# Conditioned attention and spatial-gating block followed by product-key expert retrieval

A Trainium2 kernel in raw Bass, and a series of changes to it. Each change is traced through the code, then its result is given.

The kernel streams weights through four slots of `ring`, runs the attention and gated-MLP part for 256 tokens, and then retrieves experts for 16 pairs of token tile and head. For each pair the tensor engine scores the keys, the vector engine picks 16 experts and the gpsimd engine gathers their rows, in two groups of eight, into `u_ring` and `v_ring`, which reuse the bytes of `ring`. The vector engine takes the dot products with `h_sb` in `dots`, the scalar engine turns them into the diagonal matrices `diag` in `weigh`, and the tensor engine adds the weighted rows (all but three of the last group's) into two PSUM banks per tile in `add_rows`. Counting semaphores order the engines: `dots_done` and `v_used` free the gathered rows and `diag_ready` and `v_in` release the matmuls. On the scalar, vector and tensor engines the first and last pairs are written out and most middle pairs run in `Fori` loops; the gpsimd engine's one `Fori` loop covers all pairs.

## The inputs

The reference program's inputs, by name, type and shape:

~~~text
x: float32 [1, 256, 1024]
c: float32 [1, 1024]
w_cond: float32 [1, 1024, 6144]
b_cond: float32 [1, 6144]
w_in: float32 [1, 1024, 4608]
w_attn_up: float32 [1, 512, 1024]
w_gmlp_up: float32 [1, 512, 1024]
w_out: float32 [1, 1024, 1024]
sgu_ln_g: float32 [1, 8, 64]
sgu_ln_b: float32 [1, 8, 64]
w_spatial: float32 [1, 8, 128, 128]
b_spatial: float32 [1, 8, 128]
ln1_g: float32 [1, 1024]
ln1_b: float32 [1, 1024]
w_peer_q: float32 [1, 1024, 2048]
peer_sub_keys: float32 [1, 8, 2, 128, 128]
peer_u: float32 [1, 16384, 1024]
peer_v: float32 [1, 16384, 1024]
ln2_g: float32 [1, 1024]
ln2_b: float32 [1, 1024]
~~~

## The kernel

This version passes the check below. Parts that the changes do not touch are left out, as marked.

~~~python
from contextlib import ExitStack
import concourse.bass as bass
from concourse import mybir
F32 = mybir.dt.float32
I32 = mybir.dt.int32
U32 = mybir.dt.uint32
ALU = mybir.AluOpType
ACT = mybir.ActivationFunctionType
AX_X = mybir.AxisListType.X
P = 128
SEQ = 256
D = 1024
TILES = SEQ // P
KC = D // P
HEADS = 8
HD = 64
WIDTH = HEADS * HD
WC = WIDTH // P
BLK = 512
SLOTS = 4
PAIRS = TILES * HEADS
NKEYS = 128
TOPK = 16
GROUP = 8
SHIFT, MASK = 4, TOPK - 1
ALPHA = 2.0 ** 0.25
EPS = 1e-5
LOWEST = -3.0e38
FAR = -1.0e30
STREAM = [("c", 0), ("c", 1), ("c", 2), ("c", 3), ("in", 0), ("in", 1), ("c", 4), ("in", 2), ("c", 5), ("c", 6),
          ("in", 3), ("c", 7), ("in", 4), ("c", 8), ("in", 5), ("c", 9), ("in", 6), ("c", 10), ("in", 7), ("c", 11),
          ("in", 8), ("ua", 0), ("ug", 0), ("o", 0), ("o", 1)]
SLOT = {b: n % SLOTS for n, b in enumerate(STREAM)}
TURN = {b: n // SLOTS for n, b in enumerate(STREAM)}
IN_Q, IN_K, IN_V, IN_GU, IN_GV, IN_GA, IN_GG = 0, 1, 2, 3, 4, 5, 7
PIECES = 18
TE_ROWS = {0: 2, 1: 2, 2: 2, 3: 1}
DVE_ROWS = (1, 3, 5)
PE_ROWS = tuple(e for e in range(GROUP) if e not in DVE_ROWS)
GT1, SH2, SC2, GT2 = range(4)
LN_G, LN_B = 0, 1
UROW, VROW, ROWS = 4, 12, 16
def build(nc, x, c, w_cond, b_cond, w_in, w_attn_up, w_gmlp_up, w_out, sgu_ln_g, sgu_ln_b,
          w_spatial, b_spatial, ln1_g, ln1_b, w_peer_q, peer_sub_keys, peer_u, peer_v, ln2_g, ln2_b, out):
    with ExitStack() as ctx:
        def sb(name, shape, dt=F32):
            return ctx.enter_context(nc.sbuf_tensor(name, shape, dt))
        def sem(name):
            return ctx.enter_context(nc.semaphore(name))
# ... lines 50 to 82 left out
        EARLY = 6
# ... lines 84 to 117 left out
        wts = small[:, 2854:2870].rearrange("p (a k) -> p a k", a=2)
        idx = small[:, 2870:2902].bitcast(U32)
        def row(first, e):
            r = (first + e) % ROWS
            return ring[:, r * D:(r + 1) * D]
        u_ring = [row(UROW, e) for e in range(GROUP)]
        v_ring = [row(VROW, e) for e in range(GROUP)]
        def slot(b):
            return ring[:, SLOT[b] * KC * BLK:(SLOT[b] + 1) * KC * BLK]
        bank = [ctx.enter_context(nc.psum_tensor(f"bank{i}", [P, BLK], F32)) for i in range(8)]
        PIECE_BANKS = (0, 1)
        SCORE_BANKS = (2, 3)
        TURN_BANK, GATE_BANK, ATTN_BANK, COND_BANK = 4, 5, 6, 7
        UP_BANKS = ((0, 1, 4, 5), (4, 5, 2, 3))
        OUT_BANKS = ((2, 3), (4, 5))
        XT_BANKS, HT_BANKS = (2, 3, 4, 5), (6, 7)
        WT_BANKS = (2, 3, 4, 5, 6, 2)
        Q_BANK, QT_BANK = 0, 1
        ACC_BANKS = ((2, 3), (4, 5))
        x_in = sem("x_in")
        c_in = sem("c_in")
        bcond_in = [sem(f"bcond_in{i}") for i in range(2)]
        keys_in = sem("keys_in")
        spat_in = sem("spat_in")
        sgu_in = sem("sgu_in")
# ... lines 143 to 162 left out
        cond_saved = sem("cond_saved")
        xT_ready = sem("xT_ready")
        mod1_ready = sem("mod1_ready")
        wT_ready = sem("wT_ready")
        wT_saved = sem("wT_saved")
        hT_saved_act = sem("hT_saved_act")
        hT_saved_dve = sem("hT_saved_dve")
        h2T_ready = sem("h2T_ready")
        h2T_saved = sem("h2T_saved")
        piece_ready = sem("piece_ready")
        piece_saved = sem("piece_saved")
        gvar_ready = sem("gvar_ready")
        gstd_ready = sem("gstd_ready")
        vv_ready = sem("vv_ready")
        scores_ready = sem("scores_ready")
        max_ready = sem("max_ready")
        exp_done = sem("exp_done")
        probs_ready = sem("probs_ready")
        turned = sem("turned")
# ... lines 182 to 198 left out
        idx_ready = sem("idx_ready")
        wexp_done = sem("wexp_done")
        rsum_ready = sem("rsum_ready")
        dots_done = sem("dots_done")
        gelu_done = sem("gelu_done")
        wts_ready = sem("wts_ready")
        diag_ready = sem("diag_ready")
        v_used = sem("v_used")
        out_ready = sem("out_ready")
        pool_turn = sem("pool_turn")
        dve_turn = sem("dve_turn")
        def hold(engine, turn, s, value):
            engine.wait_ge(s, value)
            engine.sem_inc(turn, 1)
        block = ctx.enter_context(nc.Block())
        @block.sync
        def _(sp):
            w_of = {
                "c": w_cond[0].rearrange("(p k) n -> p k n", k=KC),
                "in": w_in[0].rearrange("(k p) n -> p k n", p=P),
                "o": w_out[0].rearrange("(k p) n -> p k n", p=P),
            }
            up_of = {"ua": w_attn_up[0].rearrange("(k p) n -> p k n", p=P),
                     "ug": w_gmlp_up[0].rearrange("(k p) n -> p k n", p=P)}
            sp.dma_start(x_sb[:], x[0].rearrange("(t p) d -> p t d", p=P)).then_inc(x_in, 16)
            for n, b in enumerate(STREAM):
                kind, i = b
                if n >= SLOTS:
                    old, j = STREAM[n - SLOTS]
                    if old == "c":
                        sp.wait_ge(cacc_ready, j + 1)
                        if j in TE_ROWS:
                            sp.wait_ge(cond_sum, j + 1)
                    elif old == "in":
                        sp.wait_ge(piece_ready, 2 * j + 2)
                    else:
                        sp.wait_ge(up_ready, KC)
                if kind in up_of:
                    sp.dma_start(slot(b).rearrange("p (k n) -> p k n", k=WC), up_of[kind]).then_inc(w_arrived[SLOT[b]], 16)
                else:
                    dst, src = slot(b).rearrange("p (k n) -> p k n", k=KC), w_of[kind][:, :, i * BLK:(i + 1) * BLK]
                    if b in (("c", 2), ("c", 3)):
                        sp.dma_start(dst[:, 0:KC // 2, :], src[:, 0:KC // 2, :]).then_inc(c_first[i], 16)
                        dst, src = dst[:, KC // 2:KC, :], src[:, KC // 2:KC, :]
                    if b == ("in", 0):
                        sp.dma_start(dst[:, :, 0:SEQ], src[:, :, 0:SEQ]).then_inc(in0_first, 16)
                        dst, src = dst[:, :, SEQ:BLK], src[:, :, SEQ:BLK]
                    sp.dma_start(dst, src).then_inc(w_arrived[SLOT[b]], 16)
                if b == ("c", 4):
                    sp.dma_start(cond[:].rearrange("p a n -> p (a n)"),
                                 b_cond[0:1, 2 * D:6 * D].broadcast_to([P, 4 * D])).then_inc(bcond_in[1], 16)
                if b == ("c", 10):
                    sp.dma_start(ln1[:, LN_G, :], ln1_g[0:1, :].broadcast_to([P, D])).then_inc(ln1_in, 16)
                    sp.dma_start(ln1[:, LN_B, :], ln1_b[0:1, :].broadcast_to([P, D])).then_inc(ln1_in, 16)
            wq_of = w_peer_q[0].rearrange("(k p) n -> p k n", p=P)
            for h in range(HEADS):
                if h == 0:
                    sp.wait_ge(attn_ready, HEADS)
                    sp.wait_ge(gate_saved, 2)
                if h >= EARLY:
                    sp.wait_ge(merged, 4 * (h - EARLY + 1))
                sp.dma_start(wpq[:, h * KC * 256:(h + 1) * KC * 256].rearrange("p (k n) -> p k n", k=KC),
                             wq_of[:, :, h * 256:(h + 1) * 256]).then_inc(wpq_in[int(h >= EARLY)], 16)
            sp.wait_ge(cond_sum, 12)
            sp.dma_start(ln2[:, LN_G, :], ln2_g[0:1, :].broadcast_to([P, D])).then_inc(ln2_in, 16)
            sp.dma_start(ln2[:, LN_B, :], ln2_b[0:1, :].broadcast_to([P, D])).then_inc(ln2_in, 16)
            for t in range(TILES):
                for i in range(2):
                    sp.wait_ge(out_ready, 2 * t + i + 1)
                    cols = slice(i * BLK, (i + 1) * BLK)
                    sp.dma_start(out[0, t * P:(t + 1) * P, cols], h_sb[:, t, cols]).then_inc(out_stored, 16)
            sp.wait_ge(out_stored, 16 * 2 * TILES)
        @block.gpsimd
        def _(pool):
            nc.gpsimd.memset(ones[:], 1.0).then_inc(consts, 1)
            nc.gpsimd.memset(eps[:], EPS).then_inc(consts, 1)
            nc.gpsimd.memset(ident[:], 0.0).then_inc(consts, 1)
            nc.gpsimd.memset(zero_tile[:], 0.0).then_inc(consts, 1)
            nc.gpsimd.iota(iota_i[:, 0:P], pattern=[[1, P]], base=0, channel_multiplier=-1).then_inc(consts, 1)
            nc.gpsimd.iota(iota_i[:, P:3 * P], pattern=[[1, 2 * P]], base=-P, channel_multiplier=-1).then_inc(consts, 1)
            nc.gpsimd.iota(iota_i[:, 3 * P:3 * P + TOPK], pattern=[[1, TOPK]], base=0, channel_multiplier=0).then_inc(consts, 1)
            pool.wait_ge(consts, 7)
            nc.gpsimd.affine_select(out=ident[:], in_=ident[:], compare_op=ALU.not_equal, fill=1.0, base=0,
                                    pattern=[[-1, P]], channel_multiplier=1).then_inc(consts, 1)
            nc.gpsimd.tensor_copy(negdist, iota_i[:, 0:3 * P]).then_inc(consts, 1)
            nc.gpsimd.tensor_copy(iota16[:], iota_i[:, 3 * P:3 * P + TOPK]).then_inc(consts, 1)
            pool.wait_ge(consts, 10)
            nc.gpsimd.affine_select(out=negdist[:, 0:P], in_=negdist[:, 0:P], compare_op=ALU.is_ge, fill=FAR, base=0,
                                    pattern=[[-1, P]], channel_multiplier=1).then_inc(consts, 1)
            nc.gpsimd.affine_select(out=negdist[:, P:3 * P], in_=negdist[:, P:3 * P], compare_op=ALU.is_ge, fill=FAR,
                                    base=P, pattern=[[-1, 2 * P]], channel_multiplier=1).then_inc(consts, 1)
            pool.wait_ge(spat_in, 16)
            nc.gpsimd.affine_select(out=spat_nat, in_=spat_nat, compare_op=ALU.is_ge, fill=0.0, base=0,
                                    pattern=[[0, HEADS], [-1, P]], channel_multiplier=1).then_inc(spat_masked, 1)
            def gather_pair(i, a):
                p = 2 * i + a
                def gather(table, dst, e, k, landed):
                    nc.gpsimd.indirect_dma_start(
                        out=dst[e], out_offset=None, in_=table[0],
                        in_offset=bass.IndirectOffsetOnAxis(ap=idx[:, k:k + 1], axis=0)).then_inc(landed[e], 16)
                hold(pool, pool_turn, idx_ready, p + 1)
                for g in range(2):
                    n = 2 * p + g
                    first = a * TOPK + g * GROUP
                    hold(pool, pool_turn, dots_done, GROUP * n + GROUP)
                    for e in range(GROUP):
                        gather(peer_u, u_ring, e, first + e, u_in)
                    for e in range(GROUP):
                        if e % 2 == 0:
                            hold(pool, pool_turn, v_used, GROUP * n + e + 2)
                        gather(peer_v, v_ring, e, first + e, v_in)
            with pool.Fori(0, PAIRS // 2) as i:
                gather_pair(i, 0)
                gather_pair(i, 1)
        @block.scalar
        def _(act):
            act.dma_start(c_col[:, 0, :], c[0].rearrange("(p k) -> p k", k=KC)).then_inc(c_in, 16)
            act.dma_start(b1, b_cond[0, 0:2 * D].rearrange("(k n) -> k n", n=P)).then_inc(bcond_in[0], 16)
            act.wait_ge(c_in, 16)
            nc.scalar.activation(c_col[:, 1, :], c_col[:, 0, :], ACT.Tanh, scale=0.5).then_inc(silu_tanh, 1)
            def root(n):
                act.wait_ge(var_ready, n + 1)
                nc.scalar.activation(std[:, n, 0:1], moments[:, n, 1:2], ACT.Sqrt, bias=eps[:]).then_inc(std_ready, 1)
            act.wait_ge(consts, 2)
            root(0)
            root(1)
            def save_wT(n):
                act.wait_ge(wT_ready, n + 1)
                dst = spatT[:, 4 * n:4 * n + 4, :] if n < 2 else keysT[:, 4 * n - 8:4 * n - 4, :]
                nc.scalar.activation(dst.rearrange("p g t -> p (g t)"), bank[WT_BANKS[n]][:], ACT.Copy).then_inc(wT_saved, 1)
            act.wait_ge(xT_ready, 1)
            act.wait_ge(mod1_ready, 2)
            for r in (0, 2):
                for m in range(2):
                    k = 2 * r + m
                    nc.scalar.activation(hT[:, k, :], bank[XT_BANKS[r]][:, m * SEQ:(m + 1) * SEQ], ACT.Identity,
                                         scale=mod1[:, 1, k:k + 1], bias=mod1[:, 0, k:k + 1]).then_inc(hT_saved_act, 1)
            act.dma_start(spat_nat, w_spatial[0].rearrange("g t s -> t g s")).then_inc(spat_in, 16)
            act.dma_start(keys_nat, peer_sub_keys[0].rearrange("h c n d -> n (h c) d")).then_inc(keys_in, 16)
            for i in range(2):
                act.dma_start(b_spat[i * HD:(i + 1) * HD, :, :], b_spatial[0].rearrange("(c a) t -> a c t", a=2)[i:i + 1]
                              .broadcast_to([HD, WC, P])).then_inc(b_spat_in, 16)
            for i, v in enumerate((sgu_ln_g, sgu_ln_b)):
                act.dma_start(sgu_gb[:, i, :], v[0:1].rearrange("a g d -> a (g d)").broadcast_to([P, WIDTH])).then_inc(sgu_in, 16)
            def save_h2T(t):
                act.wait_ge(h2T_ready, t + 1)
                for r in range(2):
                    nc.scalar.activation(hT[:, 4 * r:4 * r + 4, t * P:(t + 1) * P],
                                         bank[HT_BANKS[r]][:].rearrange("p (k n) -> p k n", n=P), ACT.Copy).then_inc(h2T_saved, 1)
            def piece(n):
                b, half = n // 2, n % 2
                act.wait_ge(piece_ready, n + 1)
                src = bank[PIECE_BANKS[n % 2]][:]
                two = slice(2 * half, 2 * half + 2)
                if b == IN_Q:
                    ins = nc.scalar.activation(qT[:, two, :].rearrange("p c t -> p (c t)"), src, ACT.Copy, scale=HD ** -0.5)
                elif b == IN_K:
                    ins = nc.scalar.activation(kT[:, two, :].rearrange("p c t -> p (c t)"), src, ACT.Copy)
                elif b == IN_V:
                    ins = nc.scalar.activation(v_sb[:, half, :], src, ACT.Copy)
                elif b == IN_GU:
                    ins = nc.scalar.activation(uT[:, two, :].rearrange("p c t -> p (c t)"), src, ACT.Gelu)
                elif b == IN_GV:
                    ins = nc.scalar.activation(gv[:, half, :], src, ACT.Gelu)
                else:
                    which = int(b >= IN_GG)
                    first = 4 * (b - (IN_GG if which else IN_GA)) + 2 * half
                    ins = nc.scalar.activation(gates_v[:, :, first:first + 2, which, :],
                                               src.rearrange("p (c t n) -> p t c n", c=2, t=TILES), ACT.Tanh, scale=0.5)
                ins.then_inc(piece_saved, 1)
            for n in range(2 * IN_GA):
# ... lines 370 to 373 left out
                if n == 5:
                    for m in range(2, 6):
                        save_wT(m)
            act.wait_ge(gvar_ready, 1)
            nc.scalar.activation(gst[:, 2, :], gst[:, 1, :], ACT.Sqrt, bias=eps[:], scale=1.0 / HD).then_inc(gstd_ready, 1)
            for j in range(HEADS + 2):
                if j < HEADS:
                    for t in range(TILES):
                        act.wait_ge(max_ready, 2 * j + t + 1)
                        cols = slice(0, P) if t == 0 else slice(P, 3 * P)
                        nc.scalar.activation(probs[:, j % 2, cols], probs[:, j % 2, cols], ACT.Exp, bias=amax[:, j, t:t + 1],
# ... lines 385 to 387 left out
                if 1 <= j <= HEADS:
                    act.wait_ge(turned, j)
                    if j >= 3:
                        act.wait_ge(attn_ready, j - 2)
                    nc.scalar.activation(probsT[:, (j - 1) % 2, :], bank[TURN_BANK][:, 0:3 * P], ACT.Copy).then_inc(turned_saved, 1)
                if j == HEADS:
                    piece(PIECES - 1)
                if j >= 3 and j % 2 == 1:
                    m = (j - 3) // 2
                    act.wait_ge(attn_ready, 2 * m + 2)
                    nc.scalar.activation(attnT[:, m, :], bank[ATTN_BANK][:, (m % 2) * SEQ:(m % 2 + 1) * SEQ],
                                         ACT.Copy).then_inc(attn_saved, 1)
            def save_scores(p):
                if not (isinstance(p, int) and p == 0):
                    act.wait_ge(q_ready, p)
                    nc.scalar.activation(q_tok, bank[Q_BANK][:, 0:256], ACT.Copy).then_inc(q_saved, 1)
                act.wait_ge(qT_ready, p + 1)
                nc.scalar.activation(qTs.rearrange("p c t -> p (c t)"), bank[QT_BANK][:, 0:256], ACT.Copy).then_inc(qT_saved, 1)
                act.wait_ge(s_ready, p + 1)
                nc.scalar.activation(sc, bank[QT_BANK][:, 256:512], ACT.Copy).then_inc(s_saved, 1)
            def softmax_exp(p, a):
                act.wait_ge(best_ready, p + 1)
                nc.scalar.activation(expv[:, a, :], best, ACT.Exp, bias=nbest[:, a:a + 1],
                                     accum_out=esum[:, a:a + 1]).then_inc(wexp_done, 1)
            def weigh(i, a, following=True):
                p = 2 * i + a
                if following:
                    save_scores(p + 1)
                for g in range(2):
                    n = 2 * p + g
                    act.wait_ge(dots_done, GROUP * n + 2 * GROUP)
                    nc.scalar.activation(gcol[:, g, :], acol[:, g, :], ACT.Gelu).then_inc(gelu_done, 1)
                    act.wait_ge(wts_ready, n + 1)
                    for e in PE_ROWS if (following, g) == (False, 1) else range(GROUP):
                        if e % 2 == 0:
                            act.wait_ge(v_used, GROUP * n + e + 2)
                        nc.scalar.activation(diag[:, e, :], ident[:], ACT.Copy, scale=wts[:, g, e:e + 1]).then_inc(diag_ready, 1)
                    if g == 0 and following:
                        softmax_exp(p + 1, 1 - a)
            root(2)
            root(3)
            save_h2T(0)
            save_scores(0)
            softmax_exp(0, 0)
            weigh(0, 0)
            root(4)
            root(5)
            weigh(0, 1)
            save_h2T(1)
            with act.Fori(1, PAIRS // 2 - 1) as i:
                weigh(i, 0)
                weigh(i, 1)
            root(6)
            weigh(PAIRS // 2 - 1, 0)
            weigh(PAIRS // 2 - 1, 1, following=False)
            root(7)
        @block.vector
        def _(dve):
            steps = [0]
            def link(ins):
                steps[0] += 1
                ins.then_inc(dve_step, 1)
                dve.wait_ge(dve_step, steps[0])
            V = nc.vector
# ... lines 452 to 459 left out
            def normalise(n, dst, src):
                dve.wait_ge(std_ready, n + 1)
                link(V.reciprocal(std[:, n, 1:2], std[:, n, 0:1]))
                return V.tensor_scalar(dst, src, moments[:, n, 0:1], std[:, n, 1:2], ALU.subtract, ALU.mult)
# ... lines 464 to 470 left out
            for t in range(TILES):
                normalise(t, h_sb[:, t, :], x_sb[:, t, :]).then_inc(xn_done, 1)
            def cond_block(n):
                b = ("c", n)
# ... lines 475 to 492 left out
            def cond_save(n):
# ... lines 494 to 499 left out
                V.scalar_tensor_tensor(out=part, in0=bank[COND_BANK][:], scalar=one, in1=part,
                                       op0=ALU.add, op1=ALU.add).then_inc(cond_saved, 1)
            for n in range(4):
                cond_block(n)
            dve.wait_ge(cond_sum, 4)
            V.tensor_copy(mod1[:, 0, :], bank[COND_BANK][:, 0:KC]).then_inc(mod1_ready, 1)
            V.tensor_scalar(mod1[:, 1, :], bank[COND_BANK][:, KC:2 * KC], 1.0, None, ALU.add).then_inc(mod1_ready, 1)
            dve.wait_ge(mod1_ready, 2)
            dve.wait_ge(xT_ready, 1)
            for r in (1, 3):
                for m in range(2):
                    k = 2 * r + m
                    V.tensor_scalar(hT[:, k, :], bank[XT_BANKS[r]][:, m * SEQ:(m + 1) * SEQ], mod1[:, 1, k:k + 1],
                                    mod1[:, 0, k:k + 1], ALU.mult, ALU.add).then_inc(hT_saved_dve, 1)
            for n in range(4, 9):
                cond_block(n)
# ... lines 516 to 518 left out
            def wide(v):
                return v.unsqueeze(2).broadcast_to([P, 2 * HEADS, HD])
# ... lines 521 to 536 left out
            def save_gate(r):
# ... lines 538 to 544 left out
                link(V.tensor_tensor(gate.rearrange("p (c t n) -> p c t n", c=2, t=TILES),
                                     bank[GATE_BANK][:].rearrange("p (c t n) -> p c t n", c=2, t=TILES),
                                     b_spat[:, 2 * r:2 * r + 2, :].unsqueeze(2).broadcast_to([P, 2, TILES, P]), ALU.add))
                V.tensor_tensor(part, part, gate, ALU.mult).then_inc(gate_saved, 1)
            dve.wait_ge(consts, 12)
            for j in range(HEADS):
# ... lines 551 to 556 left out
                for t in range(TILES):
                    cols = slice(0, P) if t == 0 else slice(P, 3 * P)
                    V.tensor_reduce(amax[:, j, t:t + 1], pj[:, cols], AX_X, ALU.max, negate=True).then_inc(max_ready, 1)
                dve.wait_ge(exp_done, 2 * j + 2)
                link(V.reciprocal(asum[:, 1, j, :], asum[:, 0, j, :]))
                for t in range(TILES):
                    cols = slice(0, P) if t == 0 else slice(P, 3 * P)
                    V.tensor_scalar(pj[:, cols], pj[:, cols], asum[:, 1, j, t:t + 1], None, ALU.mult).then_inc(probs_ready, 1)
                if j in (0, 2, 4):
                    cond_block(9 + j // 2)
# ... lines 567 to 571 left out
            def merge(t):
                tmp = scratch[:, 0:BLK]
                for r in range(KC // 2):
# ... lines 575 to 582 left out
                    V.tensor_tensor(hT[:, 2 * r:2 * r + 2, t * P:(t + 1) * P], halves[:, :, 0, :], halves[:, :, 1, :],
                                    ALU.add).then_inc(merged, 1)
            dve.wait_ge(piece_saved, PIECES)
            merge(0)
            def residual(n, t, banks, gate, halve, dst, ready, counts, base=None):
                for i in range(2):
                    cols = slice(i * BLK, (i + 1) * BLK)
# ... lines 590 to 599 left out
            def centre(n, dst, src, g):
                dve.wait_ge(var_ready, n + 1)
                link(V.scalar_tensor_tensor(out=dst, in0=src, scalar=moments[:, n, 0:1], in1=g,
                                            op0=ALU.subtract, op1=ALU.mult))
                dve.wait_ge(std_ready, n + 1)
                link(V.reciprocal(std[:, n, 1:2], std[:, n, 0:1]))
            def scale_shift(n, dst, src, b, i):
                cols = slice(i * BLK, (i + 1) * BLK)
                return V.scalar_tensor_tensor(out=dst[:, cols], in0=src[:, cols], scalar=std[:, n, 1:2], in1=b[:, cols],
                                              op0=ALU.mult, op1=ALU.add)
            TOPK_STEPS = 23
            class Steps:
                def __init__(self, p, n):
                    self.p, self.n = p, n
                def __call__(self, *many):
                    for ins in many:
                        self.n += 1
                        ins.then_inc(topk_step, 1)
                    hold(dve, dve_turn, topk_step, self.p * TOPK_STEPS + self.n)
            HALF_STEPS = 11
            def topk_halves(p):
                step = Steps(p, 0)
                hold(dve, dve_turn, s_saved, p + 1)
                half = [slice(0, NKEYS), slice(NKEYS, 2 * NKEYS)]
                hi8 = [slice(0, 8), slice(TOPK, TOPK + 8)]
                lo8 = [slice(8, TOPK), slice(TOPK + 8, 2 * TOPK)]
                step(*[V.max(top[:, hi8[c]], sc[:, half[c]]) for c in range(2)])
                step(*[V.match_replace(sr[:, half[c]], top[:, hi8[c]], sc[:, half[c]], LOWEST) for c in range(2)],
                     *[V.max_index(topi[:, hi8[c]], top[:, hi8[c]], sc[:, half[c]]) for c in range(2)])
                step(*[V.max(top[:, lo8[c]], sr[:, half[c]]) for c in range(2)])
                step(*[V.max_index(topi[:, lo8[c]], top[:, lo8[c]], sr[:, half[c]]) for c in range(2)],
                     V.tensor_tensor(cand.rearrange("p (i j) -> p i j", i=TOPK),
                                     top[:, 0:TOPK].unsqueeze(2).broadcast_to([P, TOPK, TOPK]),
                                     top[:, TOPK:2 * TOPK].unsqueeze(1).broadcast_to([P, TOPK, TOPK]), ALU.add))
                assert step.n == HALF_STEPS, step.n
            def topk_sums(p, a):
                step = Steps(p, HALF_STEPS)
                step(V.max(best[:, 0:8], cand))
                step(V.match_replace(candr, best[:, 0:8], cand, LOWEST),
                     V.max_index(pos[:, 0:8], best[:, 0:8], cand),
                     V.tensor_scalar(nbest[:, a:a + 1], best[:, 0:1], -1.0, None, ALU.mult))
                V.max(best[:, 8:TOPK], candr).then_inc(best_ready, 1)
                hold(dve, dve_turn, best_ready, p + 1)
                step(V.max_index(pos[:, 8:TOPK], best[:, 8:TOPK], candr),
                     V.tensor_copy(topf, topi))
                step(V.tensor_scalar(hilo[:, 0:TOPK], pos, SHIFT, None, ALU.logical_shift_right),
                     V.tensor_scalar(hilo[:, TOPK:2 * TOPK], pos, MASK, None, ALU.bitwise_and))
                step(V.tensor_copy(hilof, hilo))
                oh = onehot.rearrange("p (m i) -> p m i", i=TOPK)
                oh4 = onehot.rearrange("p (c k i) -> p c k i", c=2, k=TOPK)
                step(V.tensor_tensor(oh, hilof.unsqueeze(2).broadcast_to([P, 2 * TOPK, TOPK]),
                                     iota16[:].unsqueeze(1).broadcast_to([P, 2 * TOPK, TOPK]), ALU.is_equal))
                step(V.tensor_tensor(oh4, oh4, topf.rearrange("p (c i) -> p c i", c=2).unsqueeze(2)
                                     .broadcast_to([P, 2, TOPK, TOPK]), ALU.mult))
                step(V.tensor_reduce(sel, oh, AX_X, ALU.add))
                assert step.n == TOPK_STEPS, step.n
                if not (isinstance(p, int) and p == 0):
                    hold(dve, dve_turn, v_used, p * TOPK - TOPK + GROUP)
                V.scalar_tensor_tensor(out=idx[:, a * TOPK:(a + 1) * TOPK], in0=sel[:, 0:TOPK], scalar=float(NKEYS),
                                       in1=sel[:, TOPK:2 * TOPK], op0=ALU.mult, op1=ALU.add).then_inc(idx_ready, 1)
            def weights(p, a, g):
                if g == 0:
                    dve.wait_ge(wexp_done, p + 1)
                    V.reciprocal(rsum[:, a:a + 1], esum[:, a:a + 1]).then_inc(rsum_ready, 1)
                dve.wait_ge(rsum_ready, p + 1)
                dve.wait_ge(gelu_done, 2 * p + g + 1)
                V.scalar_tensor_tensor(out=wts[:, g, :], in0=gcol[:, g, :], scalar=rsum[:, a:a + 1],
                                       in1=expv[:, a, g * GROUP:(g + 1) * GROUP], op0=ALU.mult, op1=ALU.mult).then_inc(wts_ready, 1)
            def dots(i, a, t, following=True):
                p = 2 * i + a
                for g in range(2):
                    for e in range(GROUP):
                        dve.wait_ge(u_in[e], 16 * (2 * p + g + 1))
                        V.tensor_tensor_reduce(u_ring[e], u_ring[e], h_sb[:, t, :], 1.0, 0.0, ALU.mult, ALU.add,
                                               acol[:, g, e:e + 1]).then_inc(dots_done, 1)
                    if g == 0 and following:
                        topk_halves(p + 1)
                    weights(p, a, g)
                    if g == 0 and following:
                        topk_sums(p + 1, 1 - a)
            def norm_and_modulate(t):
                n = 2 + 2 * t
                ht, xt = h_sb[:, t, :], x_sb[:, t, :]
                residual(n, t, OUT_BANKS[t], GT1, 0.5, ht, o_ready, (2 * t + 1, 2 * t + 2))
                centre(n, ht, ht, ln1[:, LN_G, :])
                for i in range(2):
                    link(scale_shift(n, xt, ht, ln1[:, LN_B, :], i))
                    link(V.bn_stats(stats[:, n + 1, i, :], xt[:, i * BLK:(i + 1) * BLK]))
                V.bn_aggr(moments[:, n + 1, :], stats[:, n + 1, :, :].rearrange("p a b -> p (a b)")).then_inc(var_ready, 1)
                centre(n + 1, ht, xt, cond[:, SC2, :])
                for i in range(2):
                    scale_shift(n + 1, ht, ht, cond[:, SH2, :], i).then_inc(h2_ready, 1)
            def own_rows():
                n, t = 2 * PAIRS - 1, TILES - 1
                base = u_ring[0]
                dve.wait_ge(wts_ready, n + 1)
                dve.wait_ge(dots_done, GROUP * (n + 2))
                for e in DVE_ROWS:
                    dve.wait_ge(v_in[e], 16 * (n + 1))
# ... lines 699 to 705 left out
                return base
            def finish(t, base=None):
                n, ht = 6 + t, h_sb[:, t, :]
                if t == 0:
# ... lines 710 to 715 left out
                    scale_shift(n, ht, ht, ln2[:, LN_B, :], i).then_inc(out_ready, 1)
            dve.wait_ge(ln1_in, 32)
            dve.wait_ge(cond_saved, 8)
            norm_and_modulate(0)
            dve.wait_ge(h2_ready, 2)
            merge(1)
            dve.sem_inc(dots_done, GROUP)
            topk_halves(0)
            topk_sums(0, 0)
            dots(0, 0, 0)
            norm_and_modulate(1)
            dots(0, 1, 0)
            with dve.Fori(1, HEADS // 2) as i:
                dots(i, 0, 0)
                dots(i, 1, 0)
            dve.wait_ge(h2_ready, 2 * TILES)
            with dve.Fori(HEADS // 2, PAIRS // 2 - 1) as i:
                dots(i, 0, 1)
                dots(i, 1, 1)
            dve.wait_ge(ln2_in, 32)
            finish(0)
            dots(PAIRS // 2 - 1, 0, 1)
            dots(PAIRS // 2 - 1, 1, 1, following=False)
            finish(1, own_rows())
        @block.tensor
        def _(pe):
            T = nc.tensor
# ... lines 743 to 768 left out
            def cond_total(n):
                pe.wait_ge(cacc_ready, n + 1)
                if n > 4:
                    pe.wait_ge(cond_saved, n - 4)
                T.matmul(bank[COND_BANK][:], ones[:], cacc[:, n % 2, :], start=True, stop=True).then_inc(cond_sum, 1)
            def turn_weights(n):
                if n == 5:
                    pe.wait_ge(wT_saved, 1)
                for g in range(4):
                    src = spat_nat[:, 4 * n + g, :] if n < 2 else keys_nat[:, 4 * n - 8 + g, :]
                    last = T.transpose(bank[WT_BANKS[n]][:, g * P:(g + 1) * P], src, ident[:])
                last.then_inc(wT_ready, 1)
            def arrived(b):
                pe.wait_ge(w_arrived[SLOT[b]], 16 * (TURN[b] + 1))
            def piece(n, parts=(0, 1)):
                b, half = n // 2, n % 2
                w = slot(("in", b)).rearrange("p (k n) -> p k n", k=KC)
                if n == 0:
                    pe.wait_ge(in0_first, 16)
                elif half == 0 or n == 1:
                    arrived(("in", b))
                if n >= 2 and 0 in parts:
                    pe.wait_ge(piece_saved, n - 1)
                dst = bank[PIECE_BANKS[n % 2]]
                if b in (IN_V, IN_GV):
                    for k in range(KC):
                        last = T.matmul(dst[:], hT[:, k, half * P:(half + 1) * P], w[:, k, :], start=(k == 0), stop=(k == KC - 1))
                else:
                    for m in parts:
                        col = (2 * half + m) * P
                        for i, k in enumerate(HT_ORDER):
                            if (n, m) == (0, 0):
                                pe.wait_ge(hT_saved_dve if k // 2 % 2 else hT_saved_act, i // 2 + 1)
                            last = T.matmul(dst[:, m * SEQ:(m + 1) * SEQ], w[:, k, col:col + P], hT[:, k, :],
                                            start=(i == 0), stop=(i == KC - 1))
                if 1 in parts:
                    last.then_inc(piece_ready, 1)
            HT_ORDER = (0, 2, 1, 3, 4, 6, 5, 7)
# ... lines 807 to 829 left out
            def turn(j):
                pe.wait_ge(probs_ready, 2 * j + 2)
                if j:
                    pe.wait_ge(turned_saved, j)
                for m in range(3):
                    last = T.transpose(bank[TURN_BANK][:, m * P:(m + 1) * P], probs[:, j % 2, m * P:(m + 1) * P], ident[:])
                last.then_inc(turned, 1)
            def attend(j):
# ... lines 838 to 846 left out
                T.matmul(dst[rows, col + P:col + SEQ], vh[0], pt[:, P:2 * P], start=True, stop=False)
                T.matmul(dst[rows, col + P:col + SEQ], vh[1], pt[:, 2 * P:3 * P], start=False, stop=True).then_inc(attn_ready, 1)
            def spatial(r):
                if r == 0:
# ... lines 851 to 900 left out
                        if m == 0 and k % 2 == 0:
                            pe.wait_ge(merged, KC // 2 * t + k // 2 + 1)
                        last = T.matmul(bank[OUT_BANKS[t][m]][:], hT[:, k, t * P:(t + 1) * P], w[:, k, :],
                                        start=(k == 0), stop=(k == KC - 1))
                    last.then_inc(o_ready, 1)
            def transpose_h(t):
                for k in range(KC):
                    if k % (KC // 2) == 0:
                        pe.wait_ge(h2_ready, 2 * t + k // (KC // 2) + 1)
                    last = T.transpose(bank[HT_BANKS[k // 4]][:, k % 4 * P:(k % 4 + 1) * P], h_sb[:, t, k * P:(k + 1) * P], ident[:])
                last.then_inc(h2T_ready, 1)
            def retrieve(p, t, filler=None):
                h = p - HEADS * t
                if isinstance(p, int) and p == 0:
                    for m in range(2):
                        for k in range(KC):
                            last = T.matmul(bank[QT_BANK][:, m * P:(m + 1) * P], wpq[:, k * 256 + m * P:k * 256 + (m + 1) * P],
                                            hT[:, k, t * P:(t + 1) * P], start=(k == 0), stop=(k == KC - 1))
                else:
                    for k in range(KC):
                        last = T.matmul(bank[Q_BANK][:, 0:256], hT[:, k, t * P:(t + 1) * P],
                                        wpq[:, bass.ds((h * KC + k) * 256, 256)], start=(k == 0), stop=(k == KC - 1))
                    last.then_inc(q_ready, 1)
                    pe.wait_ge(q_saved, p)
                    for m in range(2):
                        last = T.transpose(bank[QT_BANK][:, m * P:(m + 1) * P], q_tok[:, m * P:(m + 1) * P], ident[:])
                last.then_inc(qT_ready, 1)
                if filler is not None:
                    filler()
                pe.wait_ge(qT_saved, p + 1)
                for m in range(2):
                    last = T.matmul(bank[QT_BANK][:, (2 + m) * P:(3 + m) * P], qTs[:, m, :],
                                    keysT[:].rearrange("p m n -> p (m n)")[:, bass.ds((2 * h + m) * NKEYS, NKEYS)],
                                    start=True, stop=True)
                last.then_inc(s_ready, 1)
            def clear(t):
                for m in range(2):
                    last = T.matmul(bank[ACC_BANKS[t][m]][:, 0:BLK], zeros, h_sb[:, t, m * BLK:(m + 1) * BLK], start=True,
                                    stop=False, skip_group_check=True)
                return last
            def add_rows(i, a, t, following=None):
                p = 2 * i + a
                if following is not None:
                    pe.wait_ge(s_saved, p + 1)
                    retrieve(p + 1, following)
                for g in range(2):
                    n = 2 * p + g
                    rows = PE_ROWS if (following, g) == (None, 1) else range(GROUP)
                    for i, e in enumerate(rows):
                        pe.wait_ge(v_in[e], 16 * (n + 1))
                        pe.wait_ge(diag_ready, GROUP * n + i + 1)
                        end = isinstance(p, int) and p % HEADS == HEADS - 1 and (g, i) == (1, len(rows) - 1)
                        for m in range(2):
                            last = T.matmul(bank[ACC_BANKS[t][m]][:], diag[:, e, :], v_ring[e][:, m * BLK:(m + 1) * BLK],
                                            start=False, stop=end, skip_group_check=True)
                            if end and following is None:
                                last.then_inc(acc_ready, 1)
                        if not (end and following is None):
                            last.then_inc(v_used, 1)
            zeros = zero_tile[:]
            arrived(("ua", 0))
# ... lines 962 to 968 left out
            up(1, [14])
            pe.wait_ge(h2T_saved, 2)
            pe.wait_ge(wpq_in[0], 16 * EARLY)
            retrieve(0, 0, filler=lambda: up(1, [15]))
            project(1)
            clear(0).then_inc(v_used, GROUP)
            add_rows(0, 0, 0, following=0)
            add_rows(0, 1, 0, following=0)
            transpose_h(1)
            clear(1)
            pe.wait_ge(wpq_in[1], 16 * (HEADS - EARLY))
            with pe.Fori(1, HEADS // 2 - 1) as i:
                add_rows(i, 0, 0, following=0)
                add_rows(i, 1, 0, following=0)
            pe.wait_ge(h2T_saved, 4)
            add_rows(HEADS // 2 - 1, 0, 0, following=0)
            add_rows(HEADS // 2 - 1, 1, 0, following=1)
            with pe.Fori(HEADS // 2, PAIRS // 2 - 1) as i:
                add_rows(i, 0, 1, following=1)
                add_rows(i, 1, 1, following=1)
            add_rows(PAIRS // 2 - 1, 0, 1, following=1)
            add_rows(PAIRS // 2 - 1, 1, 1)
_INS = ['x', 'c', 'w_cond', 'b_cond', 'w_in', 'w_attn_up', 'w_gmlp_up', 'w_out', 'sgu_ln_g', 'sgu_ln_b',
        'w_spatial', 'b_spatial', 'ln1_g', 'ln1_b', 'w_peer_q', 'peer_sub_keys', 'peer_u', 'peer_v', 'ln2_g', 'ln2_b']
def kernel(**inputs):
    import numpy as _np
    import concourse.bacc as _bacc
# ... lines 996 to 999 left out
    for name in _INS:
        a = _np.ascontiguousarray(inputs[name])
        arrays[f"in_{name}_dram"] = a
        args.append(nc.dram_tensor(f"in_{name}_dram", a.shape, _mybir.dt.from_np(a.dtype), kind="ExternalInput").ap())
    out = nc.dram_tensor("out_0_dram", (1, SEQ, D), F32, kind="ExternalOutput").ap()
# ... lines 1005 to 1008 left out
~~~

## The check

Each version is built for the chip and then run in the instruction-level simulator with its race detector on. The run must end, and the outputs must be finite and agree with the reference within bounds. A version can fail by a data race (a PSUM bank conflict among them), a semaphore race, a deadlock, NaN or inf, wrong values, a read of memory that it has not written, or a refusal by the build. The simulator fills memory that was never written with NaN and refuses most reads of bytes that still belong to an earlier tile.

## Change 1, to the kernel above

~~~diff
--- before.py
+++ after.py
@@ -124,13 +124,15 @@
         v_ring = [row(VROW, e) for e in range(GROUP)]
         def slot(b):
             return ring[:, SLOT[b] * KC * BLK:(SLOT[b] + 1) * KC * BLK]
-        bank = [ctx.enter_context(nc.psum_tensor(f"bank{i}", [P, BLK], F32)) for i in range(8)]
+        bank = [ctx.enter_context(nc.psum_tensor(f"bank{i}", [P, BLK], F32)) for i in range(6)]
+        h_ps = ctx.enter_context(nc.psum_tensor("h_ps", [P, D], F32))
+        bank += [h_ps[:, 0:BLK], h_ps[:, BLK:D]]
         PIECE_BANKS = (0, 1)
         SCORE_BANKS = (2, 3)
         TURN_BANK, GATE_BANK, ATTN_BANK, COND_BANK = 4, 5, 6, 7
         UP_BANKS = ((0, 1, 4, 5), (4, 5, 2, 3))
         OUT_BANKS = ((2, 3), (4, 5))
-        XT_BANKS, HT_BANKS = (2, 3, 4, 5), (6, 7)
+        XT_BANKS, HT_BANKS = (2, 3, 4, 5), ((6, 7), (4, 5))
         WT_BANKS = (2, 3, 4, 5, 6, 2)
         Q_BANK, QT_BANK = 0, 1
         ACC_BANKS = ((2, 3), (4, 5))
@@ -169,6 +171,7 @@
         hT_saved_dve = sem("hT_saved_dve")
         h2T_ready = sem("h2T_ready")
         h2T_saved = sem("h2T_saved")
+        h_shown = sem("h_shown")
         piece_ready = sem("piece_ready")
         piece_saved = sem("piece_saved")
         gvar_ready = sem("gvar_ready")
@@ -344,7 +347,11 @@
                 act.wait_ge(h2T_ready, t + 1)
                 for r in range(2):
                     nc.scalar.activation(hT[:, 4 * r:4 * r + 4, t * P:(t + 1) * P],
-                                         bank[HT_BANKS[r]][:].rearrange("p (k n) -> p k n", n=P), ACT.Copy).then_inc(h2T_saved, 1)
+                                         bank[HT_BANKS[t][r]][:].rearrange("p (k n) -> p k n", n=P), ACT.Copy).then_inc(h2T_saved, 1)
+            def show_h(t):
+                for i in range(2):
+                    nc.scalar.activation(h_ps[:, i * BLK:(i + 1) * BLK], h_sb[:, t, i * BLK:(i + 1) * BLK],
+                                         ACT.Copy).then_inc(h_shown, 1)
             def piece(n):
                 b, half = n // 2, n % 2
                 act.wait_ge(piece_ready, n + 1)
@@ -409,13 +416,15 @@
                 act.wait_ge(best_ready, p + 1)
                 nc.scalar.activation(expv[:, a, :], best, ACT.Exp, bias=nbest[:, a:a + 1],
                                      accum_out=esum[:, a:a + 1]).then_inc(wexp_done, 1)
-            def weigh(i, a, following=True):
+            def weigh(i, a, following=True, show=None):
                 p = 2 * i + a
                 if following:
                     save_scores(p + 1)
                 for g in range(2):
                     n = 2 * p + g
                     act.wait_ge(dots_done, GROUP * n + 2 * GROUP)
+                    if g == 1 and show is not None:
+                        show_h(show)
                     nc.scalar.activation(gcol[:, g, :], acol[:, g, :], ACT.Gelu).then_inc(gelu_done, 1)
                     act.wait_ge(wts_ready, n + 1)
                     for e in PE_ROWS if (following, g) == (False, 1) else range(GROUP):
@@ -427,6 +436,8 @@
             root(2)
             root(3)
             save_h2T(0)
+            act.wait_ge(h2T_saved, 2)
+            show_h(0)
             save_scores(0)
             softmax_exp(0, 0)
             weigh(0, 0)
@@ -434,7 +445,13 @@
             root(5)
             weigh(0, 1)
             save_h2T(1)
-            with act.Fori(1, PAIRS // 2 - 1) as i:
+            with act.Fori(1, HEADS // 2 - 1) as i:
+                weigh(i, 0)
+                weigh(i, 1)
+            weigh(HEADS // 2 - 1, 0)
+            act.wait_ge(h2_ready, 2 * TILES)
+            weigh(HEADS // 2 - 1, 1, show=1)
+            with act.Fori(HEADS // 2, PAIRS // 2 - 1) as i:
                 weigh(i, 0)
                 weigh(i, 1)
             root(6)
@@ -670,7 +687,7 @@
                 for g in range(2):
                     for e in range(GROUP):
                         dve.wait_ge(u_in[e], 16 * (2 * p + g + 1))
-                        V.tensor_tensor_reduce(u_ring[e], u_ring[e], h_sb[:, t, :], 1.0, 0.0, ALU.mult, ALU.add,
+                        V.tensor_tensor_reduce(u_ring[e], u_ring[e], h_ps[:], 1.0, 0.0, ALU.mult, ALU.add,
                                                acol[:, g, e:e + 1]).then_inc(dots_done, 1)
                     if g == 0 and following:
                         topk_halves(p + 1)
@@ -722,13 +739,14 @@
             dve.sem_inc(dots_done, GROUP)
             topk_halves(0)
             topk_sums(0, 0)
+            dve.wait_ge(h_shown, 2)
             dots(0, 0, 0)
             norm_and_modulate(1)
             dots(0, 1, 0)
             with dve.Fori(1, HEADS // 2) as i:
                 dots(i, 0, 0)
                 dots(i, 1, 0)
-            dve.wait_ge(h2_ready, 2 * TILES)
+            dve.wait_ge(h_shown, 2 * TILES)
             with dve.Fori(HEADS // 2, PAIRS // 2 - 1) as i:
                 dots(i, 0, 1)
                 dots(i, 1, 1)
@@ -907,7 +925,7 @@
                 for k in range(KC):
                     if k % (KC // 2) == 0:
                         pe.wait_ge(h2_ready, 2 * t + k // (KC // 2) + 1)
-                    last = T.transpose(bank[HT_BANKS[k // 4]][:, k % 4 * P:(k % 4 + 1) * P], h_sb[:, t, k * P:(k + 1) * P], ident[:])
+                    last = T.transpose(bank[HT_BANKS[t][k // 4]][:, k % 4 * P:(k % 4 + 1) * P], h_sb[:, t, k * P:(k + 1) * P], ident[:])
                 last.then_inc(h2T_ready, 1)
             def retrieve(p, t, filler=None):
                 h = p - HEADS * t
@@ -975,12 +993,12 @@
             add_rows(0, 0, 0, following=0)
             add_rows(0, 1, 0, following=0)
             transpose_h(1)
-            clear(1)
             pe.wait_ge(wpq_in[1], 16 * (HEADS - EARLY))
             with pe.Fori(1, HEADS // 2 - 1) as i:
                 add_rows(i, 0, 0, following=0)
                 add_rows(i, 1, 0, following=0)
             pe.wait_ge(h2T_saved, 4)
+            clear(1)
             add_rows(HEADS // 2 - 1, 0, 0, following=0)
             add_rows(HEADS // 2 - 1, 1, 0, following=1)
             with pe.Fori(HEADS // 2, PAIRS // 2 - 1) as i:
~~~

The change copies each h tile into the PSUM tensor `h_ps` with `show_h`, has `dots` read it there, and moves the second tile's transposes to banks 4 and 5. Two things are to be checked: whether `show_h(1)` overwrites `h_ps` only after every first-tile `dots` has read it, and whether banks 4 and 5 are free from `transpose_h(1)` until `save_h2T(1)` has read them.

`show_h(1)` runs in `weigh(HEADS // 2 - 1, 1, show=1)` at `g == 1`, behind `act.wait_ge(dots_done, GROUP * n + 2 * GROUP)`. There p is 7 and n is 15, so the wait asks for 136. `dve.sem_inc(dots_done, GROUP)` gives 8 and the first tile's eight pairs give 128, so 136 means that every first-tile read of `h_ps` has completed. `act.wait_ge(h2_ready, 2 * TILES)` has made the source tile final, and `dve.wait_ge(h_shown, 2 * TILES)` holds the second-tile dots for the copies.

Banks 4 and 5 carry `OUT_BANKS[1]` first. `norm_and_modulate(1)` passes them to `residual`, computes on from `ht`, and only then raises `h2_ready` to 3 and 4, for which `transpose_h(1)` waits. Afterwards the tensor engine writes banks 0 and 1 (`Q_BANK`, `QT_BANK`) and 2 and 3 (`ACC_BANKS[0]`) up to `pe.wait_ge(h2T_saved, 4)`. The two reads of `save_h2T(1)` bring that count from 2 to 4, and `clear(1)` stands behind the wait, so the transposes survive until they are read.

Verdict: it passes the check.

Result: the version passed the check.

## Change 2, on top of change 1

~~~diff
--- before.py
+++ after.py
@@ -436,8 +436,6 @@
             root(2)
             root(3)
             save_h2T(0)
-            act.wait_ge(h2T_saved, 2)
-            show_h(0)
             save_scores(0)
             softmax_exp(0, 0)
             weigh(0, 0)
~~~

The change removes the scalar engine's wait on `h2T_saved` and its call `show_h(0)` ahead of `save_scores(0)`. Two things are to be checked: whether `h_ps` holds the first tile of `h_sb` when `dots(0, 0, 0)` reads it, and whether `h_shown` can reach 2 before the vector engine's wait that precedes that call.

The halves of `h_ps` are `bank[6]` and `bank[7]`, and `HT_BANKS[0]` is (6, 7). `transpose_h(0)` fills them with eight transposed blocks, which `save_h2T(0)` reads. The removed `show_h(0)` was the copy that put the first tile of `h_sb` over them, so `dots(0, 0, 0)` would multiply by transposed data. That is a fault of values, but `dve.wait_ge(h_shown, 2)` stands ahead of the read and is met first.

`h_shown` is raised in `show_h`, and the call that remains is in `weigh(HEADS // 2 - 1, 1, show=1)`. The scalar engine must first get through `weigh(0, 0)`. After `save_scores(1)` it waits there for `dots_done` to reach 0 + 16. The vector engine has given 8 through `dve.sem_inc(dots_done, GROUP)`; its next increments are inside `dots(0, 0, 0)`, behind its own wait.

So the vector engine needs `h_shown` to go from 0 to 2, and the scalar engine needs `dots_done` to go from 8 to 16. Each increment lies behind the other's wait. The gpsimd engine's second group also needs 16, and the tensor engine needs a first `diag_ready` from the halted `weigh(0, 0)`.

Verdict: it deadlocks.

Result: the version deadlocked.

~~~text
DeadlockException: Deadlock detected!
simulate(): machine quiescent with 14 timeline(s) still parked — deadlock:
  Core 0: ACT waits for DVE, DVE waits for ACT.
  The program has branches, so an instruction said to be still to come may never run.
  Core 0: ACT is stuck at I-609 (Activation, kernel.py:428): dots_done (Sem186) is 8 and must be >= 16. DVE I-4815 (ISA, kernel.py:688) would add 1, but comes 2 instructions after I-1627, where DVE is stuck; 127 more instructions would add to it.
  Core 0: DVE is stuck at I-1627 (EventSemaphore, just before kernel.py:688): h_shown (Sem155) is 0 and must be >= 2. ACT I-899 (Activation, kernel.py:353) would add 1, but comes 176 instructions after I-609, where ACT is stuck; 1 more instruction would add to it.
[cut]
~~~

## Change 3, on top of change 1

~~~diff
--- before.py
+++ after.py
@@ -310,7 +310,7 @@
                         if e % 2 == 0:
                             hold(pool, pool_turn, v_used, GROUP * n + e + 2)
                         gather(peer_v, v_ring, e, first + e, v_in)
-            with pool.Fori(0, PAIRS // 2) as i:
+            for i in range(0, PAIRS // 2):
                 gather_pair(i, 0)
                 gather_pair(i, 1)
         @block.scalar
@@ -445,13 +445,13 @@
             root(5)
             weigh(0, 1)
             save_h2T(1)
-            with act.Fori(1, HEADS // 2 - 1) as i:
+            for i in range(1, HEADS // 2 - 1):
                 weigh(i, 0)
                 weigh(i, 1)
             weigh(HEADS // 2 - 1, 0)
             act.wait_ge(h2_ready, 2 * TILES)
             weigh(HEADS // 2 - 1, 1, show=1)
-            with act.Fori(HEADS // 2, PAIRS // 2 - 1) as i:
+            for i in range(HEADS // 2, PAIRS // 2 - 1):
                 weigh(i, 0)
                 weigh(i, 1)
             root(6)
@@ -743,11 +743,11 @@
             dots(0, 0, 0)
             norm_and_modulate(1)
             dots(0, 1, 0)
-            with dve.Fori(1, HEADS // 2) as i:
+            for i in range(1, HEADS // 2):
                 dots(i, 0, 0)
                 dots(i, 1, 0)
             dve.wait_ge(h_shown, 2 * TILES)
-            with dve.Fori(HEADS // 2, PAIRS // 2 - 1) as i:
+            for i in range(HEADS // 2, PAIRS // 2 - 1):
                 dots(i, 0, 1)
                 dots(i, 1, 1)
             dve.wait_ge(ln2_in, 32)
@@ -993,12 +993,12 @@
             add_rows(0, 0, 0, following=0)
             add_rows(0, 1, 0, following=0)
             transpose_h(1)
+            clear(1)
             pe.wait_ge(wpq_in[1], 16 * (HEADS - EARLY))
             with pe.Fori(1, HEADS // 2 - 1) as i:
                 add_rows(i, 0, 0, following=0)
                 add_rows(i, 1, 0, following=0)
             pe.wait_ge(h2T_saved, 4)
-            clear(1)
             add_rows(HEADS // 2 - 1, 0, 0, following=0)
             add_rows(HEADS // 2 - 1, 1, 0, following=1)
             with pe.Fori(HEADS // 2, PAIRS // 2 - 1) as i:
~~~

The change unrolls the loops on the gpsimd, scalar and vector engines, leaves the tensor engine's as `Fori`, and moves `clear(1)` to just after `transpose_h(1)`. Two things are to be checked: whether the unrolled loops count semaphores in step with the `pe.Fori` loops, and whether `clear(1)` writes banks 4 and 5 only after `save_h2T(1)` has read the transposes there.

`pe.Fori(1, HEADS // 2 - 1)` gives i = 1, 2 and the second loop gives 4, 5, 6; each Python range gives the indices of the `Fori` loop that it replaces. `add_rows` waits for `16 * (n + 1)` on `v_in` and `GROUP * n + i + 1` on `diag_ready`, while the unrolled engines supply 16 per row and 8 per group. With p of 2 or more, the tests for p == 0 are false in either form. The counts stay in step.

`HT_BANKS[1]` and `ACC_BANKS[1]` are both (4, 5). The last transpose of `transpose_h(1)` raises `h2T_ready` to 2, which releases the first read of `save_h2T(1)`, from bank 4. The next tensor instruction is now the first matmul of `clear(1)`, which writes bank 4 with `start=True` and `zeros`. The wait for those reads, `pe.wait_ge(h2T_saved, 4)`, comes only after the loop.

The scalar engine's read is therefore ordered behind the transposes but not against the clear. The Trainium skill, in "PSUM — Partial Sum Buffer", says that a TensorE write and a ScalarE read on one bank and quadrant at once collide and the reader mostly gets wrong data. A clear that lands first leaves zeros in place of the transposed tile.

Verdict: it fails with a data race.

Result: the version failed with a data race.

~~~text
PsumBankConflict: PSUM bank conflict (core 0): Activation READ(bank4) and the earlier PE WRITE(bank4) both use PSUM bank 4, partitions 0-31, and nothing orders them: the earlier instruction is PE instruction #714 and engine Activation is only synchronized with PE instructions through #713. Two engines may not access one 2048-byte PSUM bank within the same 32-partition quadrant at the same time, reads included and whether or not their bytes overlap (here partitions 0-127 on PE and 0-127 on Activation): the bank is one single-ported RAM per partition and the hardware does not arbitrate. On trn2 the NEFF runs to completion and NRT reports TRAINIUM_NC_ERROR_TYPE_PSUM_COLLISION (NRT_EXEC_COMPLETED_WITH_ERR, code 1004), a colliding read can return corrupted data and a colliding Activation or DVE write is mostly dropped; measured for every pairing of a PE write, an Activation read or write and a DVE read or write in one block, clean across quadrants and across banks. Order the two with a semaphore wait, or put them on different banks. (neuron-cc's scheduler fences such pairs, in a pass concourse does not run; Tile serializes the accesses to each PSUM bank.)
[cut]
~~~

## Change 4, on top of change 1

~~~diff
--- before.py
+++ after.py
@@ -310,7 +310,7 @@
                         if e % 2 == 0:
                             hold(pool, pool_turn, v_used, GROUP * n + e + 2)
                         gather(peer_v, v_ring, e, first + e, v_in)
-            with pool.Fori(0, PAIRS // 2) as i:
+            for i in range(0, PAIRS // 2):
                 gather_pair(i, 0)
                 gather_pair(i, 1)
         @block.scalar
@@ -445,13 +445,13 @@
             root(5)
             weigh(0, 1)
             save_h2T(1)
-            with act.Fori(1, HEADS // 2 - 1) as i:
+            for i in range(1, HEADS // 2 - 1):
                 weigh(i, 0)
                 weigh(i, 1)
             weigh(HEADS // 2 - 1, 0)
             act.wait_ge(h2_ready, 2 * TILES)
             weigh(HEADS // 2 - 1, 1, show=1)
-            with act.Fori(HEADS // 2, PAIRS // 2 - 1) as i:
+            for i in range(HEADS // 2, PAIRS // 2 - 1):
                 weigh(i, 0)
                 weigh(i, 1)
             root(6)
@@ -739,15 +739,14 @@
             dve.sem_inc(dots_done, GROUP)
             topk_halves(0)
             topk_sums(0, 0)
-            dve.wait_ge(h_shown, 2)
             dots(0, 0, 0)
             norm_and_modulate(1)
             dots(0, 1, 0)
-            with dve.Fori(1, HEADS // 2) as i:
+            for i in range(1, HEADS // 2):
                 dots(i, 0, 0)
                 dots(i, 1, 0)
             dve.wait_ge(h_shown, 2 * TILES)
-            with dve.Fori(HEADS // 2, PAIRS // 2 - 1) as i:
+            for i in range(HEADS // 2, PAIRS // 2 - 1):
                 dots(i, 0, 1)
                 dots(i, 1, 1)
             dve.wait_ge(ln2_in, 32)
@@ -994,14 +993,14 @@
             add_rows(0, 1, 0, following=0)
             transpose_h(1)
             pe.wait_ge(wpq_in[1], 16 * (HEADS - EARLY))
-            with pe.Fori(1, HEADS // 2 - 1) as i:
+            for i in range(1, HEADS // 2 - 1):
                 add_rows(i, 0, 0, following=0)
                 add_rows(i, 1, 0, following=0)
             pe.wait_ge(h2T_saved, 4)
             clear(1)
             add_rows(HEADS // 2 - 1, 0, 0, following=0)
             add_rows(HEADS // 2 - 1, 1, 0, following=1)
-            with pe.Fori(HEADS // 2, PAIRS // 2 - 1) as i:
+            for i in range(HEADS // 2, PAIRS // 2 - 1):
                 add_rows(i, 0, 1, following=1)
                 add_rows(i, 1, 1, following=1)
             add_rows(PAIRS // 2 - 1, 0, 1, following=1)
~~~

The change unrolls the main loops on all four engines and drops the vector engine's wait for `h_shown` to reach 2. Two things are to be checked: whether the remaining waits order both writes of `show_h(0)` before `dots(0, 0, 0)` reads `h_ps`, and whether integer loop indices leave the `end` flags and wait values in `add_rows` as they were.

On the scalar engine `show_h(0)` issues its two copies, and `save_scores(0)` follows. Its first activation raises `qT_saved`; the tensor engine then produces `s_ready`, and the activation that fills `sc` raises `s_saved` to 1. The Trainium skill, in "PSUM — Partial Sum Buffer", calls the ScalarE queue strict FIFO and says that an update attached to an engine instruction fires on its completion. `s_saved` at 1 thus stands behind both writes of `h_ps`. The vector engine waits for exactly that in `topk_halves(0)`, which precedes `dots(0, 0, 0)`, so the dropped wait was already covered. For the second tile `dve.wait_ge(h_shown, 2 * TILES)` remains, with 2 + 2 increments.

In `add_rows` the unrolled indices give p from 2 to 5 and from 8 to 13. `end` needs `p % HEADS == HEADS - 1`, that is 7 or 15, and those pairs were integers outside the loops before, so no flag changes. The values `16 * (n + 1)`, `GROUP * n + i + 1` and `p + 1` come from the same formulas; p is computed before the inner `for i, e` rebinds `i`. `p == 0` stays false for p + 1 in `retrieve`.

Verdict: it passes the check.

Result: the version passed the check.

## Change 5, on top of change 4

~~~diff
--- before.py
+++ after.py
@@ -208,11 +208,6 @@
         diag_ready = sem("diag_ready")
         v_used = sem("v_used")
         out_ready = sem("out_ready")
-        pool_turn = sem("pool_turn")
-        dve_turn = sem("dve_turn")
-        def hold(engine, turn, s, value):
-            engine.wait_ge(s, value)
-            engine.sem_inc(turn, 1)
         block = ctx.enter_context(nc.Block())
         @block.sync
         def _(sp):
@@ -299,16 +294,16 @@
                     nc.gpsimd.indirect_dma_start(
                         out=dst[e], out_offset=None, in_=table[0],
                         in_offset=bass.IndirectOffsetOnAxis(ap=idx[:, k:k + 1], axis=0)).then_inc(landed[e], 16)
-                hold(pool, pool_turn, idx_ready, p + 1)
+                pool.wait_ge(idx_ready, p + 1)
                 for g in range(2):
                     n = 2 * p + g
                     first = a * TOPK + g * GROUP
-                    hold(pool, pool_turn, dots_done, GROUP * n + GROUP)
+                    pool.wait_ge(dots_done, GROUP * n + GROUP)
                     for e in range(GROUP):
                         gather(peer_u, u_ring, e, first + e, u_in)
                     for e in range(GROUP):
                         if e % 2 == 0:
-                            hold(pool, pool_turn, v_used, GROUP * n + e + 2)
+                            pool.wait_ge(v_used, GROUP * n + e + 2)
                         gather(peer_v, v_ring, e, first + e, v_in)
             for i in range(0, PAIRS // 2):
                 gather_pair(i, 0)
@@ -632,11 +627,11 @@
                     for ins in many:
                         self.n += 1
                         ins.then_inc(topk_step, 1)
-                    hold(dve, dve_turn, topk_step, self.p * TOPK_STEPS + self.n)
+                    dve.wait_ge(topk_step, self.p * TOPK_STEPS + self.n)
             HALF_STEPS = 11
             def topk_halves(p):
                 step = Steps(p, 0)
-                hold(dve, dve_turn, s_saved, p + 1)
+                dve.wait_ge(s_saved, p + 1)
                 half = [slice(0, NKEYS), slice(NKEYS, 2 * NKEYS)]
                 hi8 = [slice(0, 8), slice(TOPK, TOPK + 8)]
                 lo8 = [slice(8, TOPK), slice(TOPK + 8, 2 * TOPK)]
@@ -656,7 +651,7 @@
                      V.max_index(pos[:, 0:8], best[:, 0:8], cand),
                      V.tensor_scalar(nbest[:, a:a + 1], best[:, 0:1], -1.0, None, ALU.mult))
                 V.max(best[:, 8:TOPK], candr).then_inc(best_ready, 1)
-                hold(dve, dve_turn, best_ready, p + 1)
+                dve.wait_ge(best_ready, p + 1)
                 step(V.max_index(pos[:, 8:TOPK], best[:, 8:TOPK], candr),
                      V.tensor_copy(topf, topi))
                 step(V.tensor_scalar(hilo[:, 0:TOPK], pos, SHIFT, None, ALU.logical_shift_right),
@@ -671,7 +666,7 @@
                 step(V.tensor_reduce(sel, oh, AX_X, ALU.add))
                 assert step.n == TOPK_STEPS, step.n
                 if not (isinstance(p, int) and p == 0):
-                    hold(dve, dve_turn, v_used, p * TOPK - TOPK + GROUP)
+                    dve.wait_ge(v_used, p * TOPK - TOPK + GROUP)
                 V.scalar_tensor_tensor(out=idx[:, a * TOPK:(a + 1) * TOPK], in0=sel[:, 0:TOPK], scalar=float(NKEYS),
                                        in1=sel[:, TOPK:2 * TOPK], op0=ALU.mult, op1=ALU.add).then_inc(idx_ready, 1)
             def weights(p, a, g):
@@ -739,6 +734,7 @@
             dve.sem_inc(dots_done, GROUP)
             topk_halves(0)
             topk_sums(0, 0)
+            dve.wait_ge(h_shown, 2)
             dots(0, 0, 0)
             norm_and_modulate(1)
             dots(0, 1, 0)
~~~

The change deletes `hold`, `pool_turn` and `dve_turn`, uses plain waits in their place, and adds a vector-engine wait for `h_shown` to reach 2 before `dots(0, 0, 0)`. Two things are to be checked: whether the plain waits still order every top-k step and gather in the unrolled code, and whether `show_h(0)` can finish without anything the vector engine does after that wait.

`hold` was a wait followed by a `sem_inc` on the turn semaphore, and each of the seven replaced calls keeps its wait with the same semaphore and value. A step call waits for `topk_step` at 23p plus its own count. `topk_halves` issues 2 + 4 + 2 + 3 = 11 steps and `topk_sums` 1 + 3 + 2 + 2 + 1 + 1 + 1 + 1 = 12, so every pair adds exactly 23, and p runs from 0 to 15 in order. `best_ready` at p + 1 orders the second eight. Indices are rewritten once `v_used` is 16p - 8, the count after the last row of pair p - 2. Gathers keep 8n + 8 on `dots_done` and 8n + e + 2 on `v_used`. Steps and gathers stay ordered.

The new `dve.wait_ge(h_shown, 2)` follows `topk_halves(0)`, which already waits for `s_saved` at 1. The scalar engine raises that in `save_scores(0)`, issued after the two copies of `show_h(0)`. Those copies need `h2T_saved` at 2, from the scalar engine's own `save_h2T(0)`, and tile 0 of `h_sb`, written in `norm_and_modulate(0)` before the wait. Two increments meet a threshold of 2, with nothing owed by the vector engine.

Verdict: it passes the check.

Result: the version passed the check.

## Change 6, to the kernel above

~~~diff
--- before.py
+++ after.py
@@ -124,7 +124,9 @@
         v_ring = [row(VROW, e) for e in range(GROUP)]
         def slot(b):
             return ring[:, SLOT[b] * KC * BLK:(SLOT[b] + 1) * KC * BLK]
-        bank = [ctx.enter_context(nc.psum_tensor(f"bank{i}", [P, BLK], F32)) for i in range(8)]
+        bank = [ctx.enter_context(nc.psum_tensor(f"bank{i}", [P, BLK], F32)) for i in range(6)]
+        h_ps = ctx.enter_context(nc.psum_tensor("h_ps", [P, D], F32))
+        bank += [h_ps[:, 0:BLK], h_ps[:, BLK:D]]
         PIECE_BANKS = (0, 1)
         SCORE_BANKS = (2, 3)
         TURN_BANK, GATE_BANK, ATTN_BANK, COND_BANK = 4, 5, 6, 7
~~~

The change allocates six single PSUM banks and one two-bank tensor `h_ps`, whose halves become `bank[6]` and `bank[7]`. Two things are to be checked: whether each half of `h_ps` lies in exactly one PSUM bank of its own, and whether every use of `ATTN_BANK`, `COND_BANK`, `HT_BANKS` and `WT_BANKS` indexes a slice as it indexed a tensor.

Each `[P, BLK]` F32 tensor takes 512 × 4 = 2048 bytes per partition, and `h_ps` with D = 1024 takes 4096. The Trainium skill, in "PSUM — Partial Sum Buffer", gives eight banks of 2 KiB per partition. The eight former tensors filled those 16 KiB, and six times 2048 plus 4096 fills them again. All sizes are multiples of 2048 and together they fill the space, so `h_ps` starts at a multiple of 2048 in whatever order the tensors are placed. Each of its halves covers one whole bank. A matmul of 512 columns into `bank[6]` or `bank[7]` stays within one bank.

The printed uses by these names take `[:]` or a column range: `bank[COND_BANK][:, KC:2 * KC]`, `bank[ATTN_BANK][:, (m % 2) * SEQ:(m % 2 + 1) * SEQ]`, `bank[HT_BANKS[r]][:].rearrange("p (k n) -> p k n", n=P)`, and bank 6 as `WT_BANKS[4]`. A column slice accepts the same indexing: `v_ring[e][:, m * BLK:(m + 1) * BLK]` already slices a slice of `ring`. Column 0 of each half is the first column of its bank, and the partition dimension still steps one row of its tensor. Each of these accesses names the same column as before, in a bank of its own.

Verdict: it passes the check.

Result: the version passed the check.
